# A change to a kernel

A Trainium2 kernel in raw Bass. Each change is traced through the code before it is run; then its result is given, and at the end why.

## The inputs

From the reference program:

~~~python
D_MODEL = 1024
BATCH = 1
SEQ = 512
DEPTH = 2
GRID_W = 64
CTX_LEN = 256
N_MIXERS = 2
N_RWKV = (DEPTH + N_MIXERS - 1) // N_MIXERS
N_MLA = DEPTH // N_MIXERS
NORM_EPS = 1e-6
RWKV_HEAD = 64
RWKV_HEADS = D_MODEL // RWKV_HEAD
DECAY_LORA = 64
ICLR_LORA = 64
GN_EPS = 64e-5
N_DIR = 2
MLA_HEADS = 16
QK_NOPE = 64
QK_ROPE = 32
V_HEAD = 64
Q_LORA = 384
KV_LORA = 256
MLA_GATE = MLA_HEADS * V_HEAD
MLA_IN = Q_LORA + KV_LORA + QK_ROPE + MLA_GATE
ROPE_THETA = 10000.0
Q_BLOCK = 128
HEAD_DIM = 64
BLK = 128
WINDOW = 128
EPS = 1e-6
NEG = -1e30
N_HEADS_A = 8
N_KV_A = 2
GROUP_A = N_HEADS_A // N_KV_A
N_HEADS_B = 8
N_KV_B = 2
GROUP_B = N_HEADS_B // N_KV_B
QA_W = N_HEADS_A * HEAD_DIM
KVA_W = N_KV_A * HEAD_DIM
QB_W = N_HEADS_B * HEAD_DIM
KVB_W = N_KV_B * HEAD_DIM
IN_AB = QA_W + 2 * KVA_W + QB_W + 2 * KVB_W
AB_SPLITS = (QA_W, QA_W + KVA_W, QA_W + 2 * KVA_W, QA_W + 2 * KVA_W + QB_W, QA_W + 2 * KVA_W + QB_W + KVB_W)
MIX_AB = QA_W + QB_W
N_HEADS_C = 8
N_GROUPS = 4
def setup_inputs(seed=0):
    out = dict(first_inputs(seed))
    for name, value in second_inputs(seed + 1).items():
        if name != "x":
            out[name + "_2"] = value
    return out
def setup_inputs(seed=0):
    import zlib
    import numpy as np
    out = dict(_drawn_inputs(seed))
    spreads = {}
    factors = {'norm_g': 2.991,
     'rwkv_w1': 6.669,
     'rwkv_w2': 5.363,
     'rwkv_a0': 5.872,
     'rwkv_k_a': 2.826,
     'rwkv_lnx_g': 4.849,
     'rwkv_lnx_b': 8.0,
     'mla_q_norm_g': 8.0,
     'mla_kv_norm_g': 8.0,
     'b_mod_2': 3.394,
     'norm_mix_2': 5.014,
     'qn_a_2': 8.0,
     'kn_a_2': 8.0,
     'sink_a_2': 8.0,
     'qn_b_2': 8.0,
     'kn_b_2': 8.0,
     'qn_c_2': 7.024,
     'kn_c_2': 7.927,
     'subln_c_2': 4.755,
     'b_group_2': 8.0,
     'b_expert_2': 5.936}
    for name, (base, spread) in spreads.items():
        noise = np.random.default_rng([zlib.crc32(name.encode()), seed]).standard_normal(out[name].shape)
        drawn = base * np.exp(spread * noise) if base else spread * noise
        out[name] = __import__('jax').numpy.asarray(drawn.astype(out[name].dtype))
    for name, factor in factors.items():
        out[name] = (out[name] * factor).astype(out[name].dtype)
    return out
~~~

## The kernel

This version passes the check below. Parts that the changes do not touch are left out, as marked.

~~~python
import math
import numpy as np
import concourse.bass as bass
from concourse import mybir
F32 = mybir.dt.float32
U32 = mybir.dt.uint32
ALU = mybir.AluOpType
ACT = mybir.ActivationFunctionType
AX = mybir.AxisListType
D = 1024
TX = 512
TC = 256
T = TX + TC
KT = 8
CH = 64
SEGS = ((0, 384), (384, 384))
ARENA = 53200
SLOT = 4096
FIRST = 20224
# ... lines 20 to 49 left out
    put("over", np.tile(96.0 * (31 - np.arange(32))[None, :], (128, 1)))
# ... lines 51 to 65 left out
        C, S, Pm = np.ones((n, T)), np.zeros((n, T)), np.zeros((n, n))
# ... lines 67 to 86 left out
    def __init__(self, nc):
        self.nc, self.had = nc, {}
# ... lines 89 to 97 left out
    def __init__(self, sem, *rounds):
        self.sem = sem
        self.rounds = [{n: i for i, n in enumerate(r)} for r in rounds]
        self.base = [sum(len(r) for r in rounds[:i]) for i in range(len(rounds) + 1)]
# ... lines 102 to 106 left out
        self.nc, self.I, self.out, self.scr, self.prm = nc, I, out, scr, prm
        self.s = Sems(nc)
        self.arena, self.ps = arena, ps
        self.top = 0
        self.where = {}
        self.landed = {}
        self.X = self.take(KT, T)
# ... lines 114 to 117 left out
        self.MODS = [self.take(24, 2), self.take(24, 2), self.take(48, 2), self.take(48, 2)]
        self.cv = self.take(KT, 32)
        self.carried = arena[:, ARENA - T:ARENA]
    def take(self, *shape):
        n = int(np.prod(shape))
        ap = self.arena[:, self.top:self.top + n]
        self.top += n
        assert self.top <= ARENA, self.top
        if len(shape) == 1:
            return ap
        names = "abcd"[:len(shape)]
        return ap.rearrange(f"p ({' '.join(names)}) -> p {' '.join(names)}", **dict(zip(names, shape)))
    def C(self, name):
        return self.where[name]
# ... lines 132 to 150 left out
def mm(pe, out, pairs):
    for i, (l, r) in enumerate(pairs):
        ins = pe.matmul(out, l, r, start=(i == 0), stop=(i == len(pairs) - 1))
    return ins
def turn4(pe, bank, srcs, ident):
    for i, src in enumerate(srcs):
        ins = pe.transpose(bank[:, i * 128:(i + 1) * 128], src, ident)
    return ins
# ... lines 159 to 165 left out
        ins = pe.matmul(out[:, 2 * j:2 * j + 2], sums[:, 128 * j:128 * j + 128], fold, start=True, stop=True)
# ... lines 167 to 170 left out
    act.activation(dst, src, ACT.Ln, scale=scale, bias=K.C("eps")[:, 0:1]).then_inc(sem, 1)
    act.wait_ge(sem, done + 1)
    act.activation(dst, dst, ACT.Exp, scale=-0.5).then_inc(sem, 1)
class Sums:
    def __init__(self, K, name, SQ, rstd, n):
        self.K, self.SQ, self.rstd, self.n = K, SQ, rstd, n
        self.segs = SEGS if n == T else ((0, TX),)
        s = K.s
        self.sq, self.summed, self.rooted = s[f"{name}_sq"], s[f"{name}_summed"], s[f"{name}_rooted"]
        self.parts = KT
# ... lines 181 to 185 left out
    def pe_sum(self, pe, k):
        K, SQ = self.K, self.SQ[k % len(self.SQ)]
# ... lines 188 to 196 left out
    def __init__(self, K, name, SQ, rstd):
        super().__init__(K, name, SQ, rstd, T)
        self.parts = T // 128
# ... lines 200 to 204 left out
        K, (b, c) = self.K, divmod(t, 3)
        pe.wait_ge(self.sq, t + 1)
        mm(pe, K.ps[:, b, 128 * c:128 * c + 128], [(K.C("ones"), self.SQ[t % 2][:, k, :]) for k in range(KT)]).then_inc(self.summed, 1)
class Norm:
    def __init__(self, K, name, H, rstd, GS, g, MOD, sh, sc, sums=None, n=T, pad=0):
        self.pad = pad
        self.K, self.H, self.rstd, self.GS, self.sums = K, H, rstd, GS, sums
        self.g, self.MOD, self.sh, self.sc = g, MOD, sh, sc
        s = K.s
        self.gain, self.scaled, self.made = s[f"{name}_gain"], s[f"{name}_scaled"], s[f"{name}_made"]
        self.streams = ((0, 0, TX), (1, TX, TC)) if n == T else ((0, 0, TX),)
        self.ready = KT * len(self.streams)
# ... lines 217 to 220 left out
    def dve_gains(self, dve):
        GS, MOD = self.GS, self.MOD
# ... lines 223 to 256 left out
    def __init__(self, K, name, w, O, MOD, gate, streams, free, first=2):
        self.K, self.w, self.O, self.MOD, self.gate, self.streams = K, w, O, MOD, gate, streams
        self.done, self.added = K.s[f"{name}_out_mm"], K.s[f"{name}_out_added"]
        self.free, self.first, self.banks = free, first, 8 - first
        self.wt = [K.land(i) for i in range(2)]
        self.total = 8 * len(streams)
# ... lines 263 to 272 left out
        K, i = self.K, 0
# ... lines 274 to 292 left out
        K, i = self.K, 0
# ... lines 294 to 300 left out
    def __init__(self, K, srcs, free):
        self.K, self.srcs, self.free = K, srcs, free
        self.land = [K.land(i) for i in range(2)]
    def sp(self, sp):
        for i, (kt, n, src) in enumerate(self.srcs):
# ... lines 306 to 310 left out
        self.K, self.s = K, K.s
# ... lines 312 to 321 left out
        self.sums = Sums(K, "in", [self.LPs[0][:, k, 0:T] for k in range(KT)], self.rstd, T)
# ... lines 323 to 329 left out
    MODS = (2, 3, 0, 1)
    def over(self, e):
        s = self.s
        e.wait_ge(s["in_mm"], 68)
        e.wait_ge(s["in_evac"], 68)
        e.wait_ge(s["in_lerp"], 48)
    def sp(self, sp):
        K, s = self.K, self.s
# ... lines 338 to 354 left out
        K, s = self.K, self.s
# ... lines 356 to 401 left out
        K, s = self.K, self.s
# ... lines 403 to 424 left out
        for dst, fn in ((self.TW, ACT.Tanh), (self.TA, ACT.Copy)):
# ... lines 426 to 430 left out
        K, s = self.K, self.s
# ... lines 432 to 434 left out
        for v, at in enumerate((0, 1 + TX, 2 + T)):
# ... lines 436 to 468 left out
        K, s = self.K, self.s
# ... lines 470 to 485 left out
    def __init__(self, K):
        self.R, self.K, self.V, self.kk = (K.take(T) for _ in range(4))
class OperandSet:
    def __init__(self, K):
        self.AR, self.EM, self.LM = (K.take(4, 2, 64) for _ in range(3))
        self.BKt = K.take(2, 4, 64)
        self.Vt = K.take(4, 64)
class Recurrence:
    BEHIND = 7
    FIRST, LAST = -34, 305
# ... lines 496 to 500 left out
        self.K, self.s, self.into = K, K.s, into
        s = K.s
        self.TW, self.TA = into.TW, into.TA
        K.top = into.inner
# ... lines 505 to 520 left out
        self.O = [q.R, q.K, q.V, q.kk, K.take(T), K.take(T), *self.yf]
# ... lines 522 to 599 left out
        K, s = self.K, self.s
# ... lines 601 to 652 left out
        K, s, i = self.K, self.s, 2 * w + d
        out, into = s[f"raw{d}_out"], s[f"raw{d}_in"]
# ... lines 655 to 666 left out
        K, s = self.K, self.s
# ... lines 668 to 686 left out
        w, _, n, _, _, _ = self.chunks[c]
        sp.dma_start(kview(self.K.slots[1], KT, 512), kchunk(w, n * 512, 512)).then_inc(self.modland[c][0], 16)
    def pe(self, pe):
        K, s = self.K, self.s
        ps = K.ps
# ... lines 692 to 726 left out
    def pe_product(self, pe, d, w, piece):
        K, i = self.K, 2 * w + d
        x, bank, ident = self.sets[d][w % 3], K.ps[:, 5, :], K.C("ident")
# ... lines 730 to 783 left out
        S = self.state(d, 4 * u + ci)
# ... lines 785 to 805 left out
    def pe_heads(self, pe, t):
        K, bd = self.K, self.K.C("bd")
        if (due := self.tail_due(t)) and due[1] in (0, 4):
            m, e = due
            src = self.yf[m % 2] if e == 0 else self.tmp
# ... lines 811 to 833 left out
        K, s, ps = self.K, self.s, self.K.ps
# ... lines 835 to 896 left out
        K, s, ps = self.K, self.s, self.K.ps
# ... lines 898 to 933 left out
    def dve(self, dve):
        K, s, ps = self.K, self.s, self.K.ps
# ... lines 936 to 944 left out
        for t, d, u, b in self.beats():
# ... lines 946 to 954 left out
            if d == 1:
# ... lines 956 to 959 left out
                if (due := self.mod_due(t)) and due[1] == 1:
                    i = due[0]
                    _, _, c, MOD, bias, _ = self.chunks[i]
# ... lines 963 to 966 left out
        K, c = self.K, (ci if d == 0 else 3 - ci)
# ... lines 968 to 993 left out
        K, inm, inv = self.K, self.inm[d], self.inv[d]
# ... lines 995 to 998 left out
        K, i, m = self.K, 2 * w + d, w // 3
# ... lines 1000 to 1004 left out
        sums = self.kds[m % 3][:, tl]
# ... lines 1006 to 1032 left out
                dve.wait_ge(self.tlv.sem, self.tlv.at(m - 3, "sum"))
# ... lines 1034 to 1046 left out
        K, i = self.K, 2 * w + d
# ... lines 1048 to 1068 left out
    def dve_diag(self, dve, w, part):
# ... lines 1070 to 1078 left out
        for b in ((2, 4), (8,))[part]:
# ... lines 1080 to 1083 left out
            X = self.X16[0:64, 0:g * b * b].rearrange("p (g i j) -> p g i j", g=g, i=b)
# ... lines 1085 to 1101 left out
    def dve_heads(self, dve, t):
        K, s, ps = self.K, self.s, self.K.ps
# ... lines 1104 to 1121 left out
        if due := self.bonus_due(t):
# ... lines 1123 to 1127 left out
            elif e == 2:
                for i, (a, n) in enumerate(SEGS):
# ... lines 1130 to 1144 left out
    def over(self, e):
        s = self.s
        e.wait_ge(self.tlv.sem, self.tlv.at(7, "out"))
        e.wait_ge(s["mod_added"], 32)
        e.wait_ge(s["yb_zero"], 192)
        e.wait_ge(s["o_stored0"], 48)
        e.wait_ge(s["o_stored1"], 48)
class RwkvOut:
    def __init__(self, K, into, rec):
        self.K, self.s, self.rec = K, K.s, rec
        self.proj = OutProj(K, "rwkv", K.I["rwkv_w_out"], rec.O, K.MODS[0], 16, ((0, 0, TX), (1, TX, TC)),
                            ((rec.opm.sem, 48), (K.s["mod_sums"], 32)))
    def sp(self, sp):
        self.proj.sp(sp)
    def pe(self, pe, sums):
        self.rec.over(pe)
        pe.wait_ge(self.s["o_landed"], 96)
        self.proj.pe(pe, sums)
    def act(self, act, sums):
        self.proj.act(act, sums)
    def dve(self, dve):
# ... lines 1166 to 1327 stand in the diff
        K.place("mC", "mS", "mP")
        self.GATE = K.take(KT, TX)
        self.QC, self.KC, self.KPE = K.take(3, TX), K.take(2, T), K.take(T)
        self.rstd, GS = K.take(T), K.take(KT, 2)
        self.inner = K.top
# ... lines 1333 to 1338 stand in the diff
        self.land = [K.land(i) for i in range(4)]
        self.land_qb = [K.land(i) for i in range(2)]
    def over(self, e):
        s = self.s
        e.wait_ge(s["mla_evac"], 17)
        e.wait_ge(s["mla_lat"], 8)
        e.wait_ge(s["mla_rope_pool"], 2)
        e.wait_ge(s["ctx2_landed"], 16)
    def sp(self, sp):
        K, s = self.K, self.s
        win = K.I["mla_w_in"]
        for c, (n0, n) in enumerate(self.chunks):
            if c < 2:
                sp.wait_ge(self.before.proj.done, 8 * (c + 1))
# ... lines 1353 to 1355 left out
        for name in ("mC", "mS", "mP"):
# ... lines 1357 to 1359 left out
        sp.dma_start(K.X[:, :, TX:T], K.I["ctx_2"].rearrange("(k p) t -> p k t", p=128)).then_inc(s["ctx2_landed"], 16)
# ... lines 1361 to 1363 left out
    def groups(self):
        for m in range(3):
            yield 0, 128 * m, 128, 0, TX
        for m in range(2):
            for a, n in SEGS:
                yield 1, 128 * m, 128, a, n
        for a, n in SEGS:
# ... lines 1371 to 1374 left out
    def pe(self, pe):
        K, s, ps = self.K, self.s, self.K.ps
        groups = [(i, self.land[c] if i in (0, 3, 9, 13) else None, kview(self.slots[c], KT, self.chunks[c][1])[:, :, c0:c0 + cn], ps[0:cn, i % 5, 0:n], a, n)
                  for i, (c, c0, cn, a, n) in enumerate(self.groups())]
# ... lines 1379 to 1398 left out
    def act(self, act):
        K, s, ps = self.K, self.s, self.K.ps
        self.sums.act_root(act)
        self.norm.act_shift(act)
        for i, (c, c0, cn, a, n) in enumerate(self.groups()):
            act.wait_ge(s["mla_mm"], i + 1)
            src = ps[0:cn, i % 5, 0:n]
            if i < 3:
                act.activation(self.sq[:, i, 0:TX], src, ACT.Square).then_inc(s["mla_sq"], 1)
                act.activation(self.QC[:, i, :], src, ACT.Copy).then_inc(s["mla_evac"], 1)
            elif i < 7:
                act.activation(self.sq[:, 3 + (i - 3) // 2, a:a + n], src, ACT.Square).then_inc(s["mla_sq"], 1)
                act.activation(self.KC[:, (i - 3) // 2, a:a + n], src, ACT.Copy).then_inc(s["mla_evac"], 1)
            elif i < 9:
                act.activation(self.KPE[0:96, a:a + n], src, ACT.Copy).then_inc(s["mla_evac"], 1)
            else:
                act.activation(self.GATE[:, i - 9, :], src, ACT.Silu).then_inc(s["mla_evac"], 1)
            if i == 8:
                rq, rk = self.rstd[:, 0:TX], self.rk.rearrange("p (j n) -> p j n", j=2)
                act.wait_ge(s["mla_sums"], 1)
                act.activation(rq, ps[:, 5, 0:TX], ACT.Ln, scale=1.0 / 384, bias=K.C("eps")[:, 0:1]).then_inc(s["mla_root"], 1)
                act.wait_ge(s["mla_sums"], 3)
                act.activation(rk, ps[:, 6:8, 0:384], ACT.Ln, scale=1.0 / 256, bias=K.C("eps")[:, 0:1]).then_inc(s["mla_root"], 1)
                act.wait_ge(s["mla_root"], 2)
                act.activation(rq, rq, ACT.Exp, scale=-0.5).then_inc(s["mla_root"], 1)
                act.activation(rk, rk, ACT.Exp, scale=-0.5).then_inc(s["mla_root"], 1)
    def dve(self, dve):
        K, s, ps = self.K, self.s, self.K.ps
# ... lines 1427 to 1438 left out
        for j, (a, n) in enumerate(SEGS):
# ... lines 1440 to 1443 left out
        dve.tensor_tensor(self.KPE[0:96, :].rearrange("p (j n) -> p j n", j=2), self.KPE[0:96, :].rearrange("p (j n) -> p j n", j=2),
                          self.sq[0:96, 1:3, 0:384], ALU.add).then_inc(lat, 1)
    def pool(self, pool):
        K, s = self.K, self.s
        pool.wait_ge(s["mla_consts"], 48)
        for j, (a, n) in enumerate(SEGS):
            pool.wait_ge(s["mla_rope_mm"], j + 1)
# ... lines 1451 to 1481 stand in the diff
            pe.wait_ge(*self.freed)
# ... lines 1483 to 1488 stand in the diff
        into.over(pe)
# ... lines 1490 to 1502 stand in the diff
                    if h == 6:
                        self.pe_values(pe, 1)
                    if h % 8 == 0:
                        pe.wait_ge(*into.land_qb[h // 8])
                    qw = kview(K.slots[h // 8], 3, 768)
                    pe.wait_ge(*self.freed)
                    mm(pe, ps[0:96, 7, :], [(qw[:, k, (h % 8) * 96:(h % 8) * 96 + 96], into.QC[:, k, :]) for k in range(3)]).then_inc(self.mm, 1)
# ... lines 1510 to 1516 stand in the diff
                    pe.wait_ge(*self.freed)
                    mm(pe, ps[0:64, 7, 0:w], [(kw[:, k, h, 0:64], into.KC[:, k, a:a + w]) for k in range(2)]).then_inc(self.mm, 1)
                    self.freed = self.evac, self.evac_at(h, f"k{part - 2}")
    def act_values(self, act, c):
        for tt in range(6):
            act.wait_ge(self.mm, tt + 1 if c == 0 else self.mm_at(5, "k1") + tt + 1)
            act.activation(self.VV[:, tt, c * 512:(c + 1) * 512], self.K.ps[:, 7, :], ACT.Copy).then_inc(self.evac, 1)
    def act(self, act):
# ... lines 1525 to 1553 stand in the diff
                elif part == 2:
                    dve.wait_ge(s["mlah_pool"], 2 * h + 1)
                    dve.wait_ge(s["mlah_rope"], 2 * h + 1)
                    dve.tensor_tensor(Q, Q, self.rt[0:96, :], ALU.add).then_inc(s["mlah_rope"], 1)
# ... lines 1558 to 1599 stand in the diff
class FinalNorm:
    def __init__(self, K, heads, before):
        self.K, self.s, self.heads, self.before = K, K.s, heads, before
        K.top = heads.into.inner
        self.CQ, self.SQ = K.take(KT, TC), [[K.take(TX) for _ in range(2)] for _ in range(2)]
        self.r, self.rr, self.ms = K.take(TX), K.take(TX), K.take(T)
    def pe_context(self, pe):
        K, s = self.K, self.s
        pe.wait_ge(s["fin_ctx"], 1)
        mm(pe, K.ps[:, 2, 0:TC], [(K.C("ones"), self.CQ[:, k, :]) for k in range(KT)]).then_inc(s["fin_sums"], 1)
    def pe_sum(self, pe, k):
        K, s = self.K, self.s
        for j in range(2):
            pe.wait_ge(s["fin_sq"], 2 * k + j + 1)
            pe.matmul(K.ps[:, j, :], K.C("ones"), self.SQ[k % 2][j], start=(k == 0), stop=(k == KT - 1), skip_group_check=True
                      ).then_inc(s["fin_sums"], 1)
    def act(self, act):
        K, s = self.K, self.s
        sums, rooted = s["fin_sums"], s["fin_rooted"]
        self.heads.over(act)
        act.activation(self.CQ, K.X[:, :, TX:T], ACT.Square).then_inc(s["fin_ctx"], 1)
        for k in range(KT):
            self.before.proj.wait_tile(act, k)
            if k >= 2:
                act.wait_ge(sums, 2 * k - 1)
            act.activation(self.SQ[k % 2][0], K.X[:, k, 0:TX], ACT.Square).then_inc(s["fin_sq"], 1)
            act.activation(self.SQ[k % 2][1], K.X[:, k, 0:TX], ACT.Square, scale=K.PR("final_g")[:, k:k + 1]).then_inc(s["fin_sq"], 1)
        act.wait_ge(sums, 16)
        act.activation(self.r, K.ps[:, 0, :], ACT.Ln, scale=1.0 / D, bias=K.C("eps")[:, 0:1]).then_inc(rooted, 1)
        act.wait_ge(rooted, 1)
        act.activation(self.rr, self.r, ACT.Exp, scale=-1.0).then_inc(rooted, 1)
        act.activation(self.r, self.r, ACT.Exp, scale=-0.5).then_inc(rooted, 1)
        act.wait_ge(s["fin_ms"], 2)
        root(K, act, rooted, 3, K.carried, self.ms, 1.0 / D)
    def dve(self, dve):
        K, s = self.K, self.s
# ... lines 1636 to 1642 left out
    def over(self, e):
        e.wait_ge(self.s["fin_vec"], 8)
        e.wait_ge(self.s["fin_rooted"], 5)
class Rope:
    def __init__(self, K, name, tiles, gains, units, tables):
        self.K, self.tiles, self.gains, self.units, self.tables = K, tiles, gains, units, tables
        self.tmp = [K.take(TX) for _ in range(2)]
        self.Z = [K.take(T) for _ in range(3)]
        self.R = [K.take(2, TX) for _ in range(2)]
        s = K.s
        self.sq, self.taken, self.summed, self.rooted = s[f"{name}_sq"], s[f"{name}_taken"], s[f"{name}_ssum"], s[f"{name}_sroot"]
        self.swapped = [s[f"{name}_swapped{i}"] for i in range(3)]
        self.cos, self.sin, self.added, self.scaled = s[f"{name}_cos"], s[f"{name}_sin"], s[f"{name}_added"], s[f"{name}_sscaled"]
        self.items = [(z, a, w) for z, tile in enumerate(tiles) for a, w in (SEGS if tile.shape[1] == T else ((0, TX),))]
# ... lines 1657 to 1679 left out
        act.activation(R, R, ACT.Exp, scale=-0.5).then_inc(self.rooted, 1)
# ... lines 1681 to 1707 left out
    def over(self, e):
        e.wait_ge(self.scaled, len(self.units))
class AbIn:
    def __init__(self, K, mark, ahead):
        self.K, self.s, self.mark = K, K.s, mark
        K.top = mark
# ... lines 1714 to 1717 left out
        GS = K.take(KT, 2)
# ... lines 1719 to 1727 left out
        K, s = self.K, self.s
# ... lines 1729 to 1735 left out
        K, s, H, rope = self.K, self.s, self.norm.H, self.rope
# ... lines 1737 to 1765 left out
        K, s = self.K, self.s
# ... lines 1767 to 1797 left out
    def over(self, e):
        self.rope.over(e)
        e.wait_ge(self.s["ab_evac"], self.VALUES)
class AbHeads:
    SCALE = 64 ** -0.5
    def __init__(self, K, into):
        self.K, self.s, self.into = K, K.s, into
        K.top = into.inner
        self.P = [[K.take(T) for _ in range(2)] for _ in range(4)]
        self.PT = [[K.take(6, 128) for _ in range(2)] for _ in range(2)]
        self.small = [K.take(4, 2) for _ in range(6)]
        self.nsink = K.take(8)
        K.top = max(K.top, into.mark + FIRST)
        self.O = K.take(KT, T)
        self.rows = [(half, m, qb) for half in range(2) for m in range(4) for qb in range(6)]
        self.N = len(self.rows)
        s = K.s
        self.scored, self.turned, self.valued = s["abh_scored"], s["abh_turned"], s["abh_valued"]
        self.max, self.expd, self.normed, self.out = s["abh_max"], s["abh_exp"], s["abh_normed"], s["abh_out"]
        self.pt, self.sinks, self.sums = s["abh_pt"], s["abh_sinks"], s["abh_sums"]
        self.sink_at = [2 * sum(h == 0 for h, _, _ in self.rows[:n]) for n in range(self.N + 1)]
        self.sum_at = [sum(2 - h for h, _, _ in self.rows[:n]) for n in range(self.N + 1)]
    def window(self, n):
        qb = self.rows[n][2]
        return max(0, qb - 1), min(4, qb + 2)
    def keys(self, n):
        half, _, qb = self.rows[n]
# ... lines 1825 to 1833 left out
        return sum(w for _, w in self.keys(n))
    def banks(self, n):
        return 1 if self.total(n) <= 512 else 2
    def cut(self, n, at, w):
        part = self.total(n) // self.banks(n)
# ... lines 1839 to 1842 left out
    def masks(self, n):
        half, _, qb = self.rows[n]
        if half or qb >= 4:
            return []
        K, w = self.K, self.keys(n)[0][1]
# ... lines 1848 to 1850 left out
    def scores(self, n, c):
        b, nb = self.slot(2 * n + c), self.banks(n)
        return self.K.ps[:, b:b + nb, 0:self.total(n) // nb]
# ... lines 1854 to 1864 left out
    def pe_scores(self, pe, n):
        K, into = self.K, self.into
        half, m, qb = self.rows[n]
# ... lines 1868 to 1871 left out
        at, ins = 0, [None, None]
# ... lines 1873 to 1886 left out
    def pe_turn(self, pe, n, c):
        pe.wait_ge(self.normed, 2 * n + c + 1)
        if n or c:
            pe.wait_ge(self.pt, 2 * n + c)
        nt, h = len(self.tiles(n)), self.half(n)
        for b in range(2):
            ins = turn4(pe, self.K.ps[:, 6 + b, :], [self.P[n % 4][c][:, i * 128:(i + 1) * 128] for i in range(b * h, min(nt, b * h + h))],
                        self.K.C("ident"))
        ins.then_inc(self.turned, 1)
    def pe_value(self, pe, n):
        half, m, _ = self.rows[n]
# ... lines 1898 to 1916 left out
    def act(self, act):
        K, ps = self.K, self.K.ps
        self.into.over(act)
        act.wait_ge(self.sums, 1)
        for what, n in self.rounds(((3, "turned"), (0, "exp"))):
            half, m, _ = self.rows[n]
            if what == "exp":
                sm = self.small[n % 6]
                for c in range(2):
# ... lines 1926 to 1928 left out
                    act.activation(self.exps(n, c).rearrange("p (s n) -> p s n", s=self.banks(n)), self.scores(n, c), ACT.Exp, bias=sm[:, 0, c:c + 1],
                                   scale=self.SCALE, accum_out=sm[:, 1, c:c + 1]).then_inc(self.expd, 1)
# ... lines 1931 to 1940 left out
    def dve(self, dve):
        K = self.K
        self.into.over(dve)
        dve.tensor_scalar(self.nsink, K.PR("sink")[:, 0:8], -1.0, None, ALU.mult).then_inc(self.sums, 1)
        dve.wait_ge(self.sums, 1)
        for what, n in self.rounds(((0, "max"), (4, "out"), (1, "norm"))):
            half, m, qb = self.rows[n]
            sm = self.small[n % 6]
            if what == "max":
                for c in range(2):
                    mx = sm[:, 0, c:c + 1]
# ... lines 1952 to 1973 left out
    def over(self, e):
        e.wait_ge(self.out, self.N)
class AbOut:
    def __init__(self, K, into, heads):
        self.K, self.heads, self.reads = K, heads, into.mark + FIRST
        self.proj = OutProj(K, "ab", K.I["w_out_ab"], [heads.O[:, k, :] for k in range(KT)], K.MODS[2], 16, ((0, 0, TX), (1, TX, TC)), ((K.s["ab_mm"], 32), (K.s["ab_mm"], 32)))
# ... lines 1980 to 1988 left out
    def over(self, e):
        e.wait_ge(self.proj.added, self.proj.total)
LAM0 = 0.8 - 0.6 * math.exp(-0.3)
class CIn:
    def __init__(self, K, mark, ahead):
        self.K, self.s, self.mark = K, K.s, mark
        K.top = mark
        self.consts = ("aC", "aR")
        self.lam = K.take(8)
        self.Qs, self.Ks, self.VV = K.take(8, TX), K.take(8, T), K.take(6, D)
        self.inner = K.top
        K.place(*self.consts)
        GS = K.take(KT, 2)
# ... lines 2002 to 2011 left out
        K, s = self.K, self.s
# ... lines 2013 to 2030 left out
        K, s, H, rope = self.K, self.s, self.norm.H, self.rope
# ... lines 2032 to 2093 left out
    def over(self, e):
        self.rope.over(e)
        e.wait_ge(self.s["c_evac"], self.VALUES)
class CHeads:
    SCALE = 64 ** -0.5
    JOBS = 32
    def __init__(self, K, into):
# ... lines 2101 to 2117 left out
    def rows(self, n):
        h, qb = divmod(n, 4)
# ... lines 2120 to 2125 left out
    def pe(self, pe):
        K, ps = self.K, self.K.ps
        self.into.over(pe)
        for what, n in self.rounds(((3, "turn"), (0, "scores"), (3, "value"))):
            h, qb = divmod(n, 4)
# ... lines 2131 to 2152 left out
    def act(self, act):
        ps = self.K.ps
        self.into.over(act)
        for what, n in self.rounds(((3, "turned"), (0, "exp"), (4, "square"))):
# ... lines 2157 to 2161 left out
            elif what == "exp":
                sm = self.small[n % 8]
                for c in range(2):
# ... lines 2165 to 2167 left out
                    act.activation(self.P[n % 4][c].rearrange("p (s n) -> p s n", n=384), self.scores_at(n, c), ACT.Exp, bias=sm[:, c:c + 1],
                                   scale=self.SCALE, accum_out=sm[:, 2 + c:3 + c]).then_inc(self.expd, 1)
# ... lines 2170 to 2196 left out
    def over(self, e):
        e.wait_ge(self.squared, self.JOBS)
class COut:
    def __init__(self, K, into, heads):
        self.K, self.s, self.into, self.heads = K, K.s, into, heads
        self.reads = into.mark + FIRST
        self.O = K.take(KT, TX)
        free = (K.s["c_mm"], 36)
        self.proj = OutProj(K, "c", K.I["w_out_c"], [self.O[:, k, :] for k in range(KT)], K.MODS[3], 16, ((0, 0, TX),), (free, free))
# ... lines 2206 to 2242 left out
    def over(self, e):
        e.wait_ge(self.proj.added, self.proj.total)
# ... lines 2245 to 2273 left out
    def over(self, e):
        e.wait_ge(self.y, self.n)
        e.wait_ge(self.y0, 3 * self.n)
        e.wait_ge(self.y1, self.n)
        for i in range(2):
            e.wait_ge(self.stored[i], 16 * ((self.n + 1 - i) // 2))
# ... lines 2280 to 2328 left out
    def act_turned(self, act, i):
        act.wait_ge(self.turned, 2 * i + 2)
        if i >= 2:
            act.wait_ge(self.ab, i - 1)
        act.activation(self.moe.HT[i % 2][:, 4:8, :], self.K.ps[:, 5, 0:4 * ROWS].rearrange("p (k t) -> p k t", k=4), ACT.Copy).then_inc(self.ht1, 1)
# ... lines 2334 to 2361 left out
    def dve_turned(self, dve, i):
        dve.wait_ge(self.turned, 2 * i + 1)
        if i >= 2:
            dve.wait_ge(self.ab, i - 1)
        dve.tensor_copy(self.moe.HT[i % 2][:, 0:4, :], self.K.ps[:, 4, 0:4 * ROWS].rearrange("p (k t) -> p k t", k=4)).then_inc(self.ht0, 1)
# ... lines 2367 to 2397 left out
    def __init__(self, K, moe, tag):
        super().__init__(K, moe, tag, range(32))
        self.lands = [K.land((q - 4) % RING) for q in range(len(self.order))]
# ... lines 2401 to 2412 left out
    def __init__(self, K, moe, tag):
        super().__init__(K, moe, tag, range(32, moe.NB))
        self.sems = [K.s[f"{tag}_w{i}"] for i in range(RING)]
# ... lines 2416 to 2429 left out
    def __init__(self, sem):
        self.sem, self.n = sem, 0
# ... lines 2432 to 2434 left out
class Moe:
    def __init__(self, K, mark, layer, heads, before, slot_free):
# ... lines 2437 to 2470 left out
        H = K.take(KT, T)
# ... lines 2472 to 2504 left out
    def over(self, e):
        e.wait_ge(self.added, 8 * self.tiles)
# ... lines 2507 to 2521 left out
    def pe_turn(self, pe, first, last):
        for i in range(2 * first, 2 * last):
            tt, c = divmod(i, 2)
            if i >= 4:
                pe.wait_ge(self.hevac, i - 3)
            turn4(pe, self.hbank(i), [self.norm.H[:, k, tt * 128:(tt + 1) * 128] for k in range(4 * c, 4 * c + 4)], self.K.C("ident")
                  ).then_inc(self.hturned, 1)
# ... lines 2529 to 2763 left out
def program(nc, I, out, scr, prm):
    with nc.sbuf_tensor("arena", [128, ARENA], F32) as arena, nc.psum_tensor("ps", [128, 8, 512], F32) as ps:
# ... lines 2766 to 3001 left out
~~~

## The check

Each version is built for the chip and then run in the instruction-level simulator with its race detector on. The run must end, and the outputs must be finite and agree with the reference within bounds. A version can fail by a data race, a semaphore race, a deadlock, NaN or inf, wrong values, a read of memory that it has not written, or a refusal by the build. The simulator fills memory that was never written with NaN and refuses most reads of bytes that still belong to an earlier tile.

## Change 1, to the kernel above

~~~diff
--- before.py
+++ after.py
@@ -1166,162 +1166,6 @@
         self.proj.dve(dve)
     def over(self, e):
         e.wait_ge(self.proj.added, self.proj.total)
-class Heads:
-    def __init__(self, K, name, jobs, width, scale, value_banks):
-        self.K, self.jobs, self.scale, self.value_banks = K, jobs, scale, value_banks
-        s = K.s
-        self.P = [K.take(T) for _ in range(4)]
-        self.PT = [K.take(6, 128) for _ in range(2)]
-        self.small = [K.take(8) for _ in range(12)]
-        self.width = width
-        self.scored, self.turned, self.valued = s[f"{name}_scored"], s[f"{name}_turned"], s[f"{name}_valued"]
-        self.max, self.expd, self.sums, self.out = s[f"{name}_max"], s[f"{name}_exp"], s[f"{name}_sums"], s[f"{name}_out"]
-        self.pt0, self.pt1 = s[f"{name}_pt0"], s[f"{name}_pt1"]
-        self.max_at, self.exp_at, self.sums_at = [0], [0], [0]
-        for q, k, segs, masks, sink, v, kts, dst in jobs:
-            copies = len(self.pieces(segs, masks)) if masks is not None else 0
-            self.max_at.append(self.max_at[-1] + copies + (2 if sink is None else 3))
-            self.exp_at.append(self.exp_at[-1] + (1 if sink is None else 2))
-            self.sums_at.append(self.sums_at[-1] + (1 if sink is None else 2))
-    @staticmethod
-    def pieces(segs, masks):
-        found, o = [], 0
-        for j, (a, w) in enumerate(segs):
-            c = 0
-            while c < w:
-                d = 128
-                mk = masks.get((j, c))
-                while mk is None and c + d < w and (j, c + d) not in masks:
-                    d += 128
-                found.append((j, c, o, d, mk))
-                o += d
-                c += d
-        return found
-    def view(self, n):
-        _, _, segs, masks, _, _, _, _ = self.jobs[n]
-        P, nk = self.P[n % 4], sum(w for _, w in segs)
-        if masks is not None:
-            return P[:, 0:nk], P[:, 0:nk], nk
-        w = segs[0][1]
-        sl = 2 * (n % 2)
-        return self.K.ps[:, sl:sl + len(segs), 0:w], P[:, 0:nk].rearrange("p (s n) -> p s n", n=w), nk
-    def halves(self, n):
-        nt = sum(w for _, w in self.jobs[n][2]) // 128
-        return (0, (nt + 1) // 2), ((nt + 1) // 2, nt)
-    def pe_scores(self, pe, n):
-        q, k, segs, _, _, _, _, _ = self.jobs[n]
-        if n >= 2:
-            pe.wait_ge(self.expd, self.exp_at[n - 1])
-        for j, (a, w) in enumerate(segs):
-            ins = mm(pe, self.K.ps[:, 2 * (n % 2) + j, 0:w], [(q, k[:, a:a + w])])
-        ins.then_inc(self.scored, 1)
-    def pe_turn(self, pe, n):
-        K, P = self.K, self.P[n % 4]
-        pe.wait_ge(self.expd, self.exp_at[n + 1])
-        for h, (c0, c1) in enumerate(self.halves(n)):
-            if n:
-                pe.wait_ge((self.pt0, self.pt1)[h], n)
-            turn4(pe, K.ps[:, 4 + h, :], [P[:, c * 128:(c + 1) * 128] for c in range(c0, c1)], K.C("ident")).then_inc(self.turned, 1)
-    def pe_value(self, pe, n):
-        _, _, _, _, _, v, kts, dst = self.jobs[n]
-        nb = len(self.value_banks)
-        pe.wait_ge(self.pt0, n + 1)
-        pe.wait_ge(self.pt1, n + 1)
-        if n >= nb:
-            pe.wait_ge(self.out, n - nb + 1)
-        mm(pe, self.K.ps[:, self.value_banks[n % nb], 0:self.width], [(self.PT[n % 2][:, c, :], v[:, kt, :]) for c, kt in enumerate(kts)]
-           ).then_inc(self.valued, 1)
-    def act_turned(self, act, n):
-        c0, c1 = self.halves(n)[1]
-        act.wait_ge(self.turned, 2 * n + 2)
-        if n >= 2:
-            act.wait_ge(self.valued, n - 1)
-        act.activation(self.PT[n % 2][:, c0:c1, :], self.K.ps[:, 5, 0:(c1 - c0) * 128].rearrange("p (c t) -> p c t", t=128), ACT.Copy
-                       ).then_inc(self.pt1, 1)
-    def act_exp(self, act, n):
-        _, _, _, _, sink, _, _, _ = self.jobs[n]
-        src, dst, _ = self.view(n)
-        sm = self.small[n % 12]
-        act.wait_ge(self.max, self.max_at[n + 1])
-        if n >= 4:
-            act.wait_ge(self.turned, 2 * (n - 4) + 2)
-        act.activation(dst, src, ACT.Exp, bias=sm[:, 0:1], scale=self.scale, accum_out=sm[:, 1:2]).then_inc(self.expd, 1)
-        if sink is not None:
-            act.activation(sm[:, 2:3], sm[:, 0:1], ACT.Exp, bias=sink).then_inc(self.expd, 1)
-    def dve_max(self, dve, n):
-        _, _, segs, masks, sink, _, _, _ = self.jobs[n]
-        src, _, _ = self.view(n)
-        mx, at = self.small[n % 12][:, 0:1], self.max_at[n]
-        dve.wait_ge(self.scored, n + 1)
-        if masks is not None:
-            if n >= 4:
-                dve.wait_ge(self.turned, 2 * (n - 4) + 2)
-            for j, c, o, d, mk in self.pieces(segs, masks):
-                ps, at = self.K.ps[:, 2 * (n % 2) + j, c:c + d], at + 1
-                if mk is None:
-                    dve.tensor_copy(src[:, o:o + d], ps).then_inc(self.max, 1)
-                else:
-                    dve.tensor_tensor(src[:, o:o + d], ps, mk, ALU.add).then_inc(self.max, 1)
-            dve.wait_ge(self.max, at)
-        if n >= 12:
-            dve.wait_ge(self.sums, self.sums_at[n - 11])
-        dve.tensor_reduce(mx, src, AX.XY if masks is None else AX.X, ALU.max).then_inc(self.max, 1)
-        dve.wait_ge(self.max, at + 1)
-        if sink is None:
-            dve.tensor_scalar(mx, mx, -self.scale, None, ALU.mult).then_inc(self.max, 1)
-        else:
-            dve.tensor_scalar(mx, mx, self.scale, sink, ALU.mult, ALU.max).then_inc(self.max, 1)
-            dve.wait_ge(self.max, at + 2)
-            dve.tensor_scalar(mx, mx, -1.0, None, ALU.mult).then_inc(self.max, 1)
-    def dve_sums(self, dve, n):
-        sink, sm = self.jobs[n][4], self.small[n % 12]
-        dve.wait_ge(self.expd, self.exp_at[n + 1])
-        if sink is not None:
-            dve.tensor_tensor(sm[:, 1:2], sm[:, 1:2], sm[:, 2:3], ALU.add).then_inc(self.sums, 1)
-            dve.wait_ge(self.sums, self.sums_at[n] + 1)
-        dve.reciprocal(sm[:, 1:2], sm[:, 1:2]).then_inc(self.sums, 1)
-    def dve_out(self, dve, n):
-        nb = len(self.value_banks)
-        dve.wait_ge(self.valued, n + 1)
-        dve.wait_ge(self.sums, self.sums_at[n + 1])
-        dve.tensor_scalar(self.jobs[n][7], self.K.ps[:, self.value_banks[n % nb], 0:self.width], self.small[n % 12][:, 1:2], None, ALU.mult
-                          ).then_inc(self.out, 1)
-    def dve_turned(self, dve, n):
-        c0, c1 = self.halves(n)[0]
-        dve.wait_ge(self.turned, 2 * n + 1)
-        if n >= 2:
-            dve.wait_ge(self.valued, n - 1)
-        dve.tensor_copy(self.PT[n % 2][:, c0:c1, :], self.K.ps[:, 4, 0:(c1 - c0) * 128].rearrange("p (c t) -> p c t", t=128)
-                        ).then_inc(self.pt0, 1)
-    def pe_round(self, pe, n):
-        N = len(self.jobs)
-        if 0 <= n < N:
-            self.pe_scores(pe, n)
-        if 0 <= n - 2 < N:
-            self.pe_value(pe, n - 2)
-        if 0 <= n - 1 < N:
-            self.pe_turn(pe, n - 1)
-    def act_round(self, act, n):
-        N = len(self.jobs)
-        if 0 <= n - 1 < N:
-            self.act_turned(act, n - 1)
-        if 0 <= n < N:
-            self.act_exp(act, n)
-    def dve_round(self, dve, n):
-        N = len(self.jobs)
-        if 0 <= n < N:
-            self.dve_max(dve, n)
-        if 0 <= n - 1 < N:
-            self.dve_sums(dve, n - 1)
-        if 0 <= n - 2 < N:
-            self.dve_out(dve, n - 2)
-        if 0 <= n - 1 < N:
-            self.dve_turned(dve, n - 1)
-    def over(self, e):
-        N = len(self.jobs)
-        e.wait_ge(self.out, N)
-        e.wait_ge(self.pt1, N)
-        e.wait_ge(self.sums, self.sums_at[N])
 class MlaIn:
     def __init__(self, K, before):
         self.K, self.s, self.before = K, K.s, before
@@ -1333,6 +1177,7 @@
         self.slots = [*K.slots, K.take(SLOT), K.take(SLOT)]
         self.H = K.take(KT, T)
         self.sq, self.rk, self.kw = K.take(5, T), K.take(T), K.take(SLOT)
+        self.end = K.top
         self.sums = Sums(K, "mlan", [self.sq[:, k, :] for k in range(2)], self.rstd, T)
         self.norm = Norm(K, "mlan", self.H, self.rstd, GS, K.PR("norm_g1"), K.MODS[1], 0, 8, self.sums)
         self.chunks = [(0, 384), (384, 288), (672, 512), (1184, 512)]
@@ -1451,31 +1296,39 @@
             pool.tensor_tensor(self.KPE[0:96, a:a + n], self.KPE[0:96, a:a + n], K.C("mC")[0:96, a:a + n], ALU.mult
                                ).then_inc(s["mla_rope_pool"], 1)
 class MlaHeads:
+    SCALE = 1.0 / math.sqrt(96)
+    N = 64
+    FIRST, LAST = -9, 68
     def __init__(self, K, into):
         self.K, self.s, self.into = K, K.s, into
         K.top = into.inner
-        self.VV, self.OT = K.take(6, D), K.take(4, D)
-        self.Qs, self.Ks = [K.take(TX) for _ in range(2)], [K.take(T) for _ in range(2)]
+        self.VV, self.O = K.take(6, D), K.take(KT, TX)
+        self.Qs, self.Ks = [K.take(TX) for _ in range(4)], [K.take(T) for _ in range(4)]
         self.rt = K.take(TX)
-        jobs = []
-        for h in range(16):
-            for qb in range(4):
-                jobs.append((self.Qs[h % 2][0:96, qb * 128:(qb + 1) * 128], self.Ks[h % 2][0:96, :], SEGS, None, None,
-                             self.VV[:, :, 64 * h:64 * h + 64], range(6), self.OT[:, qb, 64 * h:64 * h + 64]))
-        self.heads = Heads(K, "mla", jobs, 64, 1.0 / math.sqrt(96), (6,))
+        self.P = [K.take(T) for _ in range(4)]
+        K.top = max(K.top, into.end)
+        self.PT = [K.take(6, 128) for _ in range(2)]
+        self.small = [K.take(4) for _ in range(8)]
         s = K.s
         self.mm, self.evac = s["mlah_mm"], s["mlah_evac"]
-        self.O = None
+        self.scored, self.turned, self.valued = s["mlah_scored"], s["mlah_turned"], s["mlah_valued"]
+        self.max, self.expd, self.sums, self.normed = s["mlah_max"], s["mlah_exp"], s["mlah_sums"], s["mlah_normed"]
+        self.pt, self.out = s["mlah_pt"], s["mlah_out"]
     def mm_at(self, h, what):
         return 6 + 4 * h + (6 if h >= 6 else 0) + ("q", "rope", "k0", "k1").index(what) + 1
     def evac_at(self, h, what):
         return 6 + 3 * h + (6 if h >= 6 else 0) + ("q", "k0", "k1").index(what) + 1
     @staticmethod
     def due(n):
-        h, part = divmod(n + 5, 4)
+        h, part = divmod(n + 9, 4)
         return (h, part) if 0 <= h < 16 else None
+    @staticmethod
+    def job(n):
+        return 2 * (n // 8) + n % 2, n % 8 // 2
+    def scores(self, n):
+        return self.K.ps[:, 2 * (n % 2):2 * (n % 2) + 2, 0:384]
     def over(self, e):
-        self.heads.over(e)
+        e.wait_ge(self.out, self.N // 2)
     def pe_values(self, pe, c):
         kw = self.into.kw.rearrange("p (k h n) -> p k h n", k=2, h=16)
         for tt in range(6):
@@ -1483,6 +1336,30 @@
             mm(pe, self.K.ps[:, 7, :], [(self.into.KC[:, k, tt * 128:(tt + 1) * 128], kw[:, k, 8 * c:8 * c + 8, 64:128]) for k in range(2)]
                ).then_inc(self.mm, 1)
             self.freed = self.evac, (tt + 1 if c == 0 else self.evac_at(5, "k1") + tt + 1)
+    def pe_scores(self, pe, n):
+        h, qb = self.job(n)
+        if n >= 2:
+            pe.wait_ge(self.expd, n - 1)
+        for j, (a, w) in enumerate(SEGS):
+            ins = mm(pe, self.K.ps[:, 2 * (n % 2) + j, 0:w], [(self.Qs[h % 4][0:96, qb * 128:(qb + 1) * 128], self.Ks[h % 4][0:96, a:a + w])])
+        ins.then_inc(self.scored, 1)
+    def pe_turn(self, pe, n):
+        pe.wait_ge(self.normed, n + 1)
+        if n:
+            pe.wait_ge(self.pt, n)
+        for b in range(2):
+            ins = turn4(pe, self.K.ps[:, 4 + b, :], [self.P[n % 4][:, i * 128:(i + 1) * 128] for i in range(3 * b, 3 * b + 3)], self.K.C("ident"))
+        ins.then_inc(self.turned, 1)
+    def pe_value(self, pe, p):
+        pe.wait_ge(self.pt, 2 * p + 2)
+        if p:
+            pe.wait_ge(self.out, p)
+        for t in range(6):
+            for c in range(2):
+                h, _ = self.job(2 * p + c)
+                ins = pe.matmul(self.K.ps[64 * c:64 * c + 64, 6, 0:128], self.VV[:, t, 64 * h:64 * h + 64], self.PT[c][:, t, :], start=(t == 0),
+                                stop=(t == 5), skip_group_check=True)
+        ins.then_inc(self.valued, 1)
     def pe(self, pe):
         K, s, into, ps = self.K, self.s, self.into, self.K.ps
         kw = self.into.kw.rearrange("p (k h n) -> p k h n", k=2, h=16)
@@ -1490,13 +1367,18 @@
         pe.wait_ge(s["kvb_landed"], 16)
         self.freed = s["kvb_landed"], 16
         self.pe_values(pe, 0)
-        for n in range(-5, 66):
-            if 0 <= n < 64 and n % 4 == 0:
-                h = n // 4
-                pe.wait_ge(self.evac, self.evac_at(h, "k1"))
-                pe.wait_ge(s["mlah_rope"], 2 * h + 2)
-                pe.wait_ge(s["mlah_pool"], 2 * h + 2)
-            self.heads.pe_round(pe, n)
+        for n in range(self.FIRST, self.LAST):
+            if 0 <= n < self.N:
+                if n % 8 == 0:
+                    h = n // 4 + 1
+                    pe.wait_ge(self.evac, self.evac_at(h, "k1"))
+                    pe.wait_ge(s["mlah_rope"], 2 * h + 2)
+                    pe.wait_ge(s["mlah_pool"], 2 * h + 2)
+                self.pe_scores(pe, n)
+            if n >= 5 and n % 2:
+                self.pe_value(pe, (n - 5) // 2)
+            if 0 <= n - 3 < self.N:
+                self.pe_turn(pe, n - 3)
             if due := self.due(n):
                 h, part = due
                 if part == 0:
@@ -1510,7 +1392,7 @@
                     self.freed = self.evac, self.evac_at(h, "q")
                 elif part == 1:
                     pe.wait_ge(*self.freed)
-                    mm(pe, ps[0:96, 7, :], [(K.C("mP")[0:96, :], self.Qs[h % 2][0:96, :])]).then_inc(self.mm, 1)
+                    mm(pe, ps[0:96, 7, :], [(K.C("mP")[0:96, :], self.Qs[h % 4][0:96, :])]).then_inc(self.mm, 1)
                     self.freed = s["mlah_rope"], 2 * h + 1
                 else:
                     a, w = SEGS[part - 2]
@@ -1525,29 +1407,61 @@
         ps = self.K.ps
         self.into.over(act)
         self.act_values(act, 0)
-        for n in range(-5, 66):
-            self.heads.act_round(act, n)
+        for n in range(self.FIRST, self.LAST):
+            j = n - 3
+            if 0 <= j < self.N:
+                act.wait_ge(self.turned, j + 1)
+                if j >= 2:
+                    act.wait_ge(self.valued, j // 2)
+                act.activation(self.PT[j % 2].rearrange("p (b i) t -> p b (i t)", b=2), ps[:, 4:6, 0:384], ACT.Copy).then_inc(self.pt, 1)
+            if 0 <= n < self.N:
+                sm = self.small[n % 8]
+                act.wait_ge(self.max, 2 * n + 2)
+                if n >= 4:
+                    act.wait_ge(self.turned, n - 3)
+                act.activation(self.P[n % 4].rearrange("p (s n) -> p s n", s=2), self.scores(n), ACT.Exp, bias=sm[:, 0:1], scale=self.SCALE,
+                               accum_out=sm[:, 1:2]).then_inc(self.expd, 1)
             if due := self.due(n):
                 h, part = due
                 if part == 0:
                     if h == 6:
                         self.act_values(act, 1)
                     act.wait_ge(self.mm, self.mm_at(h, "q"))
-                    if h >= 2:
-                        act.wait_ge(self.heads.scored, 4 * h - 4)
-                    act.activation(self.Qs[h % 2][0:96, :], ps[0:96, 7, :], ACT.Copy).then_inc(self.evac, 1)
+                    if h >= 4:
+                        act.wait_ge(self.scored, 8 * (h // 2 - 1))
+                    act.activation(self.Qs[h % 4][0:96, :], ps[0:96, 7, :], ACT.Copy).then_inc(self.evac, 1)
                 elif part >= 2:
                     a, w = SEGS[part - 2]
                     act.wait_ge(self.mm, self.mm_at(h, f"k{part - 2}"))
-                    act.activation(self.Ks[h % 2][0:64, a:a + w], ps[0:64, 7, 0:w], ACT.Copy).then_inc(self.evac, 1)
+                    act.activation(self.Ks[h % 4][0:64, a:a + w], ps[0:64, 7, 0:w], ACT.Copy).then_inc(self.evac, 1)
     def dve(self, dve):
         K, s, ps = self.K, self.s, self.K.ps
         self.into.over(dve)
-        for n in range(-5, 66):
-            self.heads.dve_round(dve, n)
+        for n in range(self.FIRST, self.LAST):
+            if 0 <= n < self.N:
+                mx = self.small[n % 8][:, 0:1]
+                dve.wait_ge(self.scored, n + 1)
+                if n >= 8:
+                    dve.wait_ge(self.normed, n - 7)
+                dve.tensor_reduce(mx, self.scores(n), AX.XY, ALU.max).then_inc(self.max, 1)
+                dve.wait_ge(self.max, 2 * n + 1)
+                dve.tensor_scalar(mx, mx, -self.SCALE, None, ALU.mult).then_inc(self.max, 1)
+            j = n - 1
+            if 0 <= j < self.N:
+                sm, P = self.small[j % 8], self.P[j % 4]
+                dve.wait_ge(self.expd, j + 1)
+                dve.reciprocal(sm[:, 2:3], sm[:, 1:2]).then_inc(self.sums, 1)
+                dve.wait_ge(self.sums, j + 1)
+                dve.tensor_scalar(P, P, sm[:, 2:3], None, ALU.mult).then_inc(self.normed, 1)
+            if n >= 5 and n % 2:
+                p = (n - 5) // 2
+                h, qb = self.job(2 * p)
+                at = self.O[:, h // 2, 128 * qb:128 * qb + 128]
+                dve.wait_ge(self.valued, p + 1)
+                dve.tensor_tensor(at, ps[:, 6, 0:128], self.into.GATE[:, h // 2, 128 * qb:128 * qb + 128], ALU.mult).then_inc(self.out, 1)
             if due := self.due(n):
                 h, part = due
-                Q = self.Qs[h % 2][0:96, :]
+                Q = self.Qs[h % 4][0:96, :]
                 if part == 1:
                     dve.wait_ge(self.mm, self.mm_at(h, "rope"))
                     dve.tensor_tensor(self.rt[0:96, :], ps[0:96, 7, :], K.C("mS")[0:96, 0:TX], ALU.mult).then_inc(s["mlah_rope"], 1)
@@ -1558,42 +1472,28 @@
     def pool(self, pool):
         K, s = self.K, self.s
         self.into.over(pool)
-        for n in range(-5, 66):
+        for n in range(self.FIRST, self.LAST):
             if (due := self.due(n)) and due[1] == 1:
                 h = due[0]
-                Q = self.Qs[h % 2][0:96, :]
+                Q = self.Qs[h % 4][0:96, :]
                 pool.wait_ge(self.mm, self.mm_at(h, "rope"))
                 if h:
                     pool.wait_ge(s["mlah_pool"], 2 * h)
                 pool.tensor_tensor(Q, Q, K.C("mC")[0:96, 0:TX], ALU.mult).then_inc(s["mlah_pool"], 1)
                 pool.wait_ge(s["mlah_pool"], 2 * h + 1)
-                pool.tensor_copy(self.Ks[h % 2][64:96, :], self.into.KPE[64:96, :]).then_inc(s["mlah_pool"], 1)
+                pool.tensor_copy(self.Ks[h % 4][64:96, :], self.into.KPE[64:96, :]).then_inc(s["mlah_pool"], 1)
 class MlaOut:
     def __init__(self, K, into, heads):
         self.K, self.s, self.into, self.heads = K, K.s, into, heads
-        self.O = K.take(KT, TX)
-        self.proj = OutProj(K, "mla", K.I["mla_w_out"], [self.O[:, k, :] for k in range(KT)], K.MODS[1], 16, ((0, 0, TX),),
+        self.proj = OutProj(K, "mla", K.I["mla_w_out"], [heads.O[:, k, :] for k in range(KT)], K.MODS[1], 16, ((0, 0, TX),),
                             ((heads.mm, heads.mm_at(7, "q")), (heads.mm, heads.mm_at(15, "q"))), first=3)
     def sp(self, sp):
         self.proj.sp(sp)
     def pe(self, pe, fin):
-        K, s = self.K, self.s
         self.heads.over(pe)
-        for i in range(8):
-            qb, c = divmod(i, 2)
-            turn4(pe, K.ps[:, i, :], [self.heads.OT[:, qb, m * 128:(m + 1) * 128] for m in range(4 * c, 4 * c + 4)], K.C("ident")
-                  ).then_inc(s["mla_chan"], 1)
-        pe.wait_ge(s["mla_gated"], 8)
         fin.pe_context(pe)
         self.proj.pe(pe, fin)
     def dve(self, dve):
-        K, s = self.K, self.s
-        for i in range(8):
-            qb, c = divmod(i, 2)
-            at = slice(4 * c, 4 * c + 4), slice(qb * 128, (qb + 1) * 128)
-            dve.wait_ge(s["mla_chan"], i + 1)
-            dve.tensor_tensor(self.O[:, at[0], at[1]], K.ps[:, i, :].rearrange("p (k t) -> p k t", k=4), self.into.GATE[:, at[0], at[1]],
-                              ALU.mult).then_inc(s["mla_gated"], 1)
         self.proj.dve(dve)
     def over(self, e):
         e.wait_ge(self.proj.added, self.proj.total)
~~~

### Trace

1. The hunks, in order.
- Class `Heads` goes, with its P, PT, small and `mla_*` semaphores.
- `MlaIn` records `self.end = K.top` after kw.
- `MlaHeads.__init__` now has O [8,512], four Qs, four Ks, rt and four P. After a jump to `into.end` come two PT and eight small. There are nine new `mlah_` semaphores. `due` uses n + 9, and `job` and `scores` are new.
- `pe_scores` uses banks 0-3, `pe_turn` banks 4-5, `pe_value` bank 6 in two partition halves.
- The pe, act, dve and pool loops run over -9..67 with index h % 4. P is normalised in SBUF, and GATE is applied to bank 6.
- `MlaOut` loses its O, the eight turns and the gating.

2. Space from `into.inner`, in words. MlaIn has slots 0-8192, H to 14336, sq to 18176, rk to 18944 and kw to 23040. MlaHeads has VV to 6144, O to 10240, Qs to 12288, Ks to 15360, rt to 15872 and P to 18944. Is kw, read until head 15's key products, overwritten? P ends exactly where kw starts, and `K.top = max(K.top, into.end)` puts PT at 23040-24576 and small to 24608. kw is spared. The peak grows 1568 words over MlaIn's own end. The base of `inner` depends on omitted lines, so the total against 53200 cannot be formed.

3. Earlier readers of the reused bytes. Every engine that writes them calls `self.into.over`, which waits for 17 evacuations, 8 latent steps and 2 pool rope steps. H, the slots, sq and rk are then finished with. P[3] covers rk exactly; its readers belong to the `mla_lat` steps. Those bytes are free.

4. Job order. Jobs 0,1 are heads 0,1 with qb 0; jobs 6,7 are heads 0,1 with qb 3; job 8 is head 2. Jobs 62,63 are heads 14,15 with qb 3. Head h is prepared at n = 4h-9..4h-6: head 1 at -5..-2, head 15 at 51..54. For n = 8g, `h = n // 4 + 1` gives 2g+1, whose last part falls at 8g-2. The waits on `evac_at(h, "k1")`, rope 2h+2 and pool 2h+2 cover head 2g as well, because each producer works in head order.

5. Can a new Q or K overwrite one still being read? Head 4 reuses buffer 0 at n = 7; ACT waits `scored` 8*(2-1) = 8, so jobs 0-7 are scored. PE issues `pe_scores(7)` before its projection in that round, so the count arrives. Head 5 at n = 11 waits 8; head 6 at n = 15 waits 16; head 15 at n = 51 waits 48, when jobs 40-47 of heads 10,11 are done. The pool writes wait for the rope product, which waits for the Q evacuation behind that same wait. The reuse is ordered.

6. Counts on bank 7. `mm_at(5,"k1")` = 30, the second values are 31-36, and `mm_at(6,"q")` = 37. The evacuation counts are 24, 25-30 and 31. The second VV half is written at n = 15 and first read by job 32's pair; `evac_at(9,"k1")`, waited at n = 32, covers it.

7. Score banks. `pe_scores(n)` waits `expd` n-1, so job n-2's exp has read its banks; that exp had waited `max` 2(n-2)+2, so VectorE had finished too. The fp32 views are [128,2,384] on both sides. Exp into P[n % 4] waits `turned` n-3, meaning job n-4 was transposed, and that transpose had waited for normalisation. These closings hold without queue order.

8. small[n % 8]. At n = 8 the reduction waits `normed` 1: job 0's exp, reciprocal and scaling are over. `max` is raised twice per job, and 2n+1 stands between reduction and negation. The reciprocal waits `expd` j+1, and the scaling waits `sums` j+1. The same-engine read-after-write cases in this chain each have a wait, which the Trainium skill's VectorE page demands despite the DRAIN.

9. Transposes. `pe_turn(n)` waits `normed` n+1 and `pt` n. Banks 4 and 5 each take three blocks, 384 columns. The single ACT copy waits `turned` j+1 and fills all six blocks of PT[j % 2]. For j = 2 it waits `valued` 1 and for j = 3 also 1, which is pair 0, the reader of both PTs. For j = 63 it waits 31, pair 30. No PT is lost.

10. Bank 6. `pe_value(p)` interleaves two accumulation groups, both with start at t = 0. Does the second start clear the first's bits? The groups write partitions 0-63 and 64-127. The Trainium skill's PSUM page says clearing covers only the quadrants written, and groups in different quadrants are independent. Each output is VV [128,64] transposed times PT [128,128], giving [64,128], so start partitions 0 and 64 are legal. `valued` is on the last matmul, and matmuls complete in program order according to the same skill's TensorE page. The next pair waits `out` p.

11. Placement. Pair p holds heads 2g and 2g+1; `O[:, h // 2, ...]` is channel tile g, with lower and upper halves in head order. That is the channel order GATE uses (`i - 9`) and the old transposes gave. Softmax division is now applied to P before the product, which is the same arithmetic up to rounding. One operand of the gating is PSUM, the other SBUF: legal.

12. Is there a cycle of waits? In PE round n, scores need exp n-2, value at odd n needs `pt` n-3 from ACT round n-1, and turn n-3 needs normalisation from DVE round n-2. ACT's copy in round n needs that round's turn, whose PE predecessors are older ACT rounds plus value. At n = 5: value 0 needs `pt` 2 (copy 1, ACT round 4), then turn 2 needs `pt` 2. ACT copy 2 then needs turned 3 and valued 1, both issued. DVE's out at n = 5 needs `valued` 1. The last rounds: turn and copy 63 at n = 66; value 31 at n = 67 waits `pt` 64 and `out` 31; DVE raises `out` to 32. Preparation parts need only the previous round's partner. No cycle appears.

13. The tail. `over` waits only `out` 32. Pair 31's out implies all value, copy, transpose, normalisation and exp work, so dropping the old waits leaves no unfinished access to banks 0-6. Bank 7's last evacuation was waited for at n = 56. FinalNorm takes 5888 words from `inner`, below O at 6144, and only over finished VV. The projection's reads of `heads.O` follow `heads.over(pe)`. Its slot-free thresholds still fit `slots[h // 8]`.

14. The riskiest new access is the paired accumulation in bank 6; the quadrant rule plus `pe.wait_ge(self.out, p)` close it. What stays open is the arena total and any omitted reference to the removed `Heads`. Nothing printed fails, so the forecast is that the run completes with matching values.

Verdict before the run: it passes the check (chance of passing: 85 in 100).

### Result

The version failed with a data race.

~~~text
RaceCondition: Single-core race (core 0)
WRITE(arena) without proper synchronization with prior op READ(arena) which is DVE instruction #1982, but this WRITE is only synchronized with DVE instructions through #1981.
Prior Instruction I-20053 : DVE TensorTensor wait:S[mlah_rope]>=1 out=[dt.float32@arena_set+36320:[[53200, 96], [1, 512]]] in=[dt.float32@arena_set+36320:[[53200, 96], [1, 512]], dt.float32@arena_set+41440:[[53200, 96], [1, 512]]] op=AluOpType.add  update:S[mlah_rope]++1
Current Instruction I-20055 : DVE TensorTensor wait:S[mlah_mm]>=12 out=[dt.float32@arena_set+41440:[[53200, 96], [1, 512]]] in=[dt.float32@ps_set+3584:[[4096, 96], [1, 512]], dt.float32@arena_set+16496:[[53200, 96], [1, 512]]] op=AluOpType.mult  update:S[mlah_rope]++1
~~~

## Trying a fix

The prior instruction, DVE #1982, is head 0's part 2: it adds `self.rt` (offset 41440) into Q (36320). The current write to 41440 is head 1's part 1; `mm_at(1, "rope")` is 12, the `mlah_mm` count that it waits for. Through PE's bank 7 wait this proves only `mlah_rope` 1, hence "through #1981". With `divmod(n + 5, 4)` head 1's part 1 came at n = 0, after `dve_max(0)` had waited for scores that require rope 2. `divmod(n + 9, 4)` moves it to n = -4, before any job. For later heads, job waits such as `max` 2n+1 lie between. The single `rt` needs `mlah_rope` 2h before each rewrite; a wait there keeps the early preparation and needs no second buffer. No other reuse printed in `MlaHeads` shows this gap.

~~~diff
--- before.py
+++ after.py
@@ -1465,4 +1465,6 @@
                 if part == 1:
                     dve.wait_ge(self.mm, self.mm_at(h, "rope"))
+                    if h:
+                        dve.wait_ge(s["mlah_rope"], 2 * h)
                     dve.tensor_tensor(self.rt[0:96, :], ps[0:96, 7, :], K.C("mS")[0:96, 0:TX], ALU.mult).then_inc(s["mlah_rope"], 1)
                 elif part == 2:
~~~

Each head raises `mlah_rope` twice, so 2h is reached exactly when head h-1's add has finished reading `rt`. That add stands earlier in VectorE's own program, so the wait adds no cycle, and no count changes. By the message's offsets `inner` is 26080 and `small` ends at 50688, below `carried`. The remaining risk is a second fault in left-out lines, such as earlier users of the words beyond `into.end`. Chance of passing: 80 in 100.

The patched version passed the check.

The run confirms that the wait before the product into `rt` removes the reported race and that no second failure of the check stood behind it; the patched version was not run on a chip. The patch cures the fault and keeps the change whole, early preparation included. It gives up a little freedom between two VectorE steps; for heads 2 to 15 other waits already imply that order, so there it serves as a safeguard.

## Why change 1 failed

The deciding rule is the message's: between compute instructions such as these two, a write needs the earlier read of the same bytes covered by a wait, directly or through a chain of waits, or by an explicit drain, also when both are on one engine. Before the change that order was borrowed: VectorE reached the next head's part 1 only behind `scored`, and PE had scored only behind `mlah_rope` 2h+2 of the head before. The prologue has no scores to borrow from.

For a chip it is unclear. The Trainium skill's VectorE page measures stale read-after-write, but its case is not a write behind a read, and it says that an unheld op may start before the drain ends.

The trace in hindsight. No step asked about the reuse of `rt`. Step 1 lists it and step 2 counts its words, while steps 5 and 8 check reuse of Q, K and `small`. Step 8 even applied the same-engine rule, but only to the softmax chain. Step 12's "Preparation parts need only the previous round's partner" looked for a cycle and took the ordering of those parts for granted. Read literally it is also false: ACT's part 0 waits for PE's product of the same round and, from head 4 on, for `scored`. That makes no cycle, as the passing run confirms.

The printed lines were enough: `self.rt = K.take(TX)` is one buffer for 16 heads. Running heads 0 and 1 through rounds -8, -7 and -4 finds no wait on the first head's add.

Step 14's "Nothing printed fails" is therefore false. The recounts in steps 2, 4, 5, 6 and 13 hold.

To carry over. When a change shifts or thins a software pipeline's rounds, check each reused tile, single-buffered scratch included: for the trips in the prologue as well as a steady one, find the wait that covers the previous reader, on the same engine too, since it may have come only through a wait for other work, here the scores, that now falls later.
